# A change to a kernel

A Trainium2 kernel in Tile for eight cores. Each change is traced through the code before it is run; then its result is given, and at the end why.

## The inputs

From the reference program:

~~~python
D_MODEL = 1024
BATCH = 1
SEQ = 1024
DEPTH = 2
CHUNK = 64
Q_BLOCK = 2 * CHUNK
N_MIXERS = 2
CONV_WIDTH = 3
MIX_WIDTH = D_MODEL
SB_HEADS = 16
SB_HEAD_DIM = MIX_WIDTH // SB_HEADS
N_MEM = 256
MEM_HEADS = 4
MEM_HEAD_DIM = 128
MEM_WIDTH = MEM_HEADS * MEM_HEAD_DIM
IN_WIDTH = 3 * MIX_WIDTH + MEM_WIDTH
OUT_WIDTH = MIX_WIDTH + MEM_WIDTH
D_FF = -(-(8 * D_MODEL) // (3 * 256)) * 256
N_CONV_LAYERS = (DEPTH + N_MIXERS - 1) // N_MIXERS
EPS = 1e-6
kernel_name = "hybrid_shortconv_stickbreaking_memxattn"
_drawn_inputs = setup_float32
def setup_float32(seed: int = 0) -> dict:
    key = jax.random.key(0)
    ks = jax.random.split(key, 13)
    f32 = jnp.float32
    x = jax.random.normal(ks[0], (BATCH, SEQ, D_MODEL), f32)
    mem = jax.random.normal(ks[1], (BATCH, N_MEM, D_MODEL), f32)
    w_in = jax.random.normal(ks[2], (DEPTH, D_MODEL, IN_WIDTH), f32) * D_MODEL ** -0.5
    w_out = jax.random.normal(ks[3], (DEPTH, OUT_WIDTH, D_MODEL), f32) * OUT_WIDTH ** -0.5
    w_mem_kv = jax.random.normal(ks[4], (DEPTH, D_MODEL, 2 * MEM_WIDTH), f32) * D_MODEL ** -0.5
    w_conv = jax.random.normal(ks[5], (N_CONV_LAYERS, CONV_WIDTH, MIX_WIDTH), f32) * CONV_WIDTH ** -0.5
    w_ffn_in = jax.random.normal(ks[6], (DEPTH, D_MODEL, 2 * D_FF), f32) * D_MODEL ** -0.5
    w_ffn_out = jax.random.normal(ks[7], (DEPTH, D_FF, D_MODEL), f32) * D_FF ** -0.5
    g_mix = 1.0 + 0.02 * jax.random.normal(ks[8], (DEPTH, D_MODEL), f32)
    g_mem = 1.0 + 0.02 * jax.random.normal(ks[9], (DEPTH, D_MODEL), f32)
    g_ffn = 1.0 + 0.02 * jax.random.normal(ks[10], (DEPTH, D_MODEL), f32)
    g_q = 1.0 + 0.02 * jax.random.normal(ks[11], (DEPTH, MEM_HEAD_DIM), f32)
    g_k = 1.0 + 0.02 * jax.random.normal(ks[12], (DEPTH, MEM_HEAD_DIM), f32)
    return {"x": x, "mem": mem, "w_in": w_in, "w_out": w_out, "w_mem_kv": w_mem_kv,
            "w_conv": w_conv, "w_ffn_in": w_ffn_in, "w_ffn_out": w_ffn_out,
            "g_mix": g_mix, "g_mem": g_mem, "g_ffn": g_ffn, "g_q": g_q, "g_k": g_k}
def setup_float32(seed=0):
    import zlib
    import numpy as np
    out = dict(_drawn_inputs(seed))
    spreads = {}
    factors = {'g_mem': 8.0, 'g_ffn': 3.366, 'g_q': 8.0, 'g_k': 8.0}
    for name, (base, spread) in spreads.items():
        noise = np.random.default_rng([zlib.crc32(name.encode()), seed]).standard_normal(out[name].shape)
        drawn = base * np.exp(spread * noise) if base else spread * noise
        out[name] = __import__('jax').numpy.asarray(drawn.astype(out[name].dtype))
    for name, factor in factors.items():
        out[name] = (out[name] * factor).astype(out[name].dtype)
    return out
def setup_inputs():
    return {k: jnp.asarray(v).astype(jnp.bfloat16) for k, v in setup_float32(0).items()}
~~~

## The kernel

This version passes the check below.

~~~python
from concourse import mybir
import concourse.bass as bass
BF = mybir.dt.bfloat16
F32 = mybir.dt.float32
I32 = mybir.dt.int32
AF = mybir.ActivationFunctionType
ALU = mybir.AluOpType
AX = mybir.AxisListType
ALL = ("core_a", "core_b", "hbm")
EPS = 1e-6
NEG = -1e30
def input_shard_spec():
    return {
        "w_out": (None, None, ALL),
        "w_ffn_out": (None, None, ALL),
        "w_conv": (None, None, ALL),
    }
def kernel(tc, ins, outs):
    nc = tc.nc
    x, mem = ins["x"][0], ins["mem"][0]
    out = outs[0][0]
    pid = nc.partition_id()
    par = pid % 2
    head = pid // 2
    ch2 = nc.s_assert_within(pid + 16 - ((pid + 2) // 8) * 2, 16, 21,
                             skip_runtime_bounds_check_because="pid is in range(8), so the value is in 16..21")
    dv, ac, pe, gp, sp = nc.vector, nc.scalar, nc.tensor, nc.gpsimd, nc.sync
    with tc.sbuf_pool(name="wts", bufs=1) as wp, \
            tc.sbuf_pool(name="acts", bufs=1) as ap, \
            tc.sbuf_pool(name="work", bufs=2) as wk, \
            tc.psum_pool(name="psum", bufs=1) as pp:
        def acc(name="acc"):
            return pp.tile([128, 512], F32, name=name, tag="acc", bufs=5)
        def small(shape, dt, name="sm"):
            return pp.tile(shape, dt, name=name, tag="sm", bufs=3)
        xrt = ap.tile([128, 16, 512], BF, name="xrt")
        xr = [xrt[:, 8 * h:8 * h + 8, :] for h in range(2)]
        xv = xrt[:].rearrange("p a b -> p (a b)").rearrange("p (R k f) -> p R k f", R=8, k=8)
        x1 = [ap.tile([128, 8, 512], BF, name=f"x1{h}") for h in range(2)]
        hb = [[ap.tile([128, 8, 512], BF, name=f"hb{h}{t}") for t in range(3)] for h in range(2)]
        mx = [hb[h][0] for h in range(2)]
        mo = [hb[h][1][:].rearrange("p a b -> p (a b)").rearrange("p (t r f) -> p t r f", t=2, r=8) for h in range(2)]
        ssx = ap.tile([128, 8], F32, name="ssx")
        ssr = [[ap.tile([128, 8, 4], F32, name=f"ssr{h}{i}") for i in range(3)] for h in range(2)]
        def flat(t, lo, n):
            return t[:, lo:lo + n, :].rearrange("p a b -> p (a b)")
        identf = ap.tile([128, 128], F32, name="identf")
        ident = ap.tile([128, 128], BF, name="ident")
        negm = ap.tile([128, 128], BF, name="negm")
        ntri = ap.tile([128, 128], BF, name="ntri")
        nones = ap.tile([128, 128], BF, name="nones")
        onesb = ap.tile([128, 1], BF, name="onesb")
        c128 = ap.tile([128, 1], F32, name="c128")
        for t in (ident, identf):
            dv.memset(t[:], 0.0)
            gp.affine_select(t[:], t[:], pattern=[[-1, 128]], compare_op=ALU.not_equal, fill=1.0, base=0, channel_multiplier=1)
        warmact = wk.tile([128, 1], F32, name="warmact", tag="s4", bufs=2)
        dv.memset(warmact[:], 0.0)
        ac.activation(warmact[:], warmact[:], AF.Square)
        dv.memset(negm[:], 0.0)
        gp.affine_select(negm[:], negm[:], pattern=[[1, 128]], compare_op=ALU.is_gt, fill=NEG, base=0, channel_multiplier=-1)
        dv.memset(nones[:], -1.0)
        gp.affine_select(ntri[:], nones[:], pattern=[[-1, 128]], compare_op=ALU.is_ge, fill=0.0, base=0, channel_multiplier=1)
        dv.memset(onesb[:], 1.0 / 1024)
        nhalf = ap.tile([128, 8], F32, name="nhalf")
        dv.memset(nhalf[:], -0.5)
        dv.memset(c128[:], 1.0 / 128)
        xown = wk.tile([128, 512], F32, name="xown", tag="g1", bufs=2)[:].bitcast(BF)
        sp.dma_start(out=xown, in_=x[bass.ds(pid * 128, 128), :])
        grow = ap.tile([34, 128], BF, name="grow")
        ac.dma_start(out=grow[0:16, :], in_=ins["g_mem"].rearrange("l (k p) -> (l k) p", p=128))
        ac.dma_start(out=grow[16:24, :], in_=ins["g_mix"][0].rearrange("(k p) -> k p", p=128))
        ac.dma_start(out=grow[24:26, :], in_=ins["g_ffn"][:, bass.ds(pid * 128, 128)])
        ac.dma_start(out=grow[26:27, :], in_=ins["g_mix"][1:2, bass.ds(pid * 128, 128)])
        ac.dma_start(out=grow[27:29, :], in_=ins["g_q"][:, :])
        ac.dma_start(out=grow[29:31, :], in_=ins["g_k"][:, :])
        ac.dma_start(out=grow[31:34, :], in_=ins["w_conv"][0])
        shared = [xrt[:]] + [t[:] for t in x1 + hb[0] + hb[1] + ssr[0] + ssr[1] + [ssx]]
        NS = 40
        msched = tc.manual_schedule(engines={mybir.EngineType.PE, mybir.EngineType.Activation, mybir.EngineType.DVE, mybir.EngineType.SP, mybir.EngineType.Pool})
        msched.__enter__()
        cctx = tc.collective(replica_groups=[list(range(8))], shared_outs=shared, sems=NS)
        cc = cctx.__enter__()
        nsem = [0]
        def bcast(dst, src, pattern, mode="repeat"):
            s = cc.sems[nsem[0]]
            nsem[0] += 1
            inc = cc.remote_dma_broadcast_einops(dst, src, remote_sem=s, **{mode: pattern})
            cc.wait_inc(s, inc, acquire=[dst])
        def gate(t, src):
            dv.tensor_copy(t[:, 0, 0:1], src)
        def load_kv(l):
            raw = flat(hb[1][2], 4, 4).rearrange("p (k n) -> p k n", k=8) if l else \
                wk.tile([128, 8, 256], BF, name="kvraw", tag="kvraw", bufs=1)
            for s in range(2):
                sp.dma_start(
                    out=raw[:, :, s * 128:(s + 1) * 128],
                    in_=ins["w_mem_kv"][l][:, bass.ds(head * 128 + s * 512, 128)].rearrange("(k p) n -> p k n", p=128))
            return raw
        def load_q(l, t):
            sp.dma_start(out=t, in_=ins["w_in"][l][:, bass.ds(head * 128 + 3072, 128)].rearrange("(k p) n -> p k n", p=128))
        def load_in_part(l, t, s):
            sp.dma_start(out=t[:, :, s * 128:(s + 1) * 128],
                         in_=ins["w_in"][l][:, bass.ds(pid * 128 + s * 1024, 128)].rearrange("(k p) n -> p k n", p=128))
        def load_in(l, after=None):
            t = wp.tile([128, 8, 384], BF, name=f"win{l}")
            if after is not None:
                gate(t, after)
            for s in range(3):
                load_in_part(l, t, s)
            return t
        def load_out(l, after=None):
            t = wp.tile([128, 12, 128], BF, name=f"wout{l}")
            if after is not None:
                gate(t, after)
            sp.dma_start(out=t[:], in_=ins["w_out"][l].rearrange("(k p) n -> p k n", p=128))
            return t
        def load_f1(l, after=None):
            t = wp.tile([128, 8, 768], BF, name="wf1", tag="wf1")
            if after is not None:
                gate(t, after)
            for s in range(2):
                sp.dma_start(out=t[:, :, s * 256:(s + 1) * 256],
                             in_=ins["w_ffn_in"][l][:, bass.ds(pid * 256 + s * 2816, 256)].rearrange("(k p) n -> p k n", p=128))
            for s in range(2):
                sp.dma_start(out=t[:, :, 512 + s * 128:640 + s * 128],
                             in_=ins["w_ffn_in"][l][:, bass.ds(ch2 * 128 + s * 2816, 128)].rearrange("(k p) n -> p k n", p=128))
            return t
        def load_f2(l, after=None):
            t = wp.tile([128, 22, 128], BF, name="wf2", tag="wf2")
            if after is not None:
                gate(t, after)
            sp.dma_start(out=t[:], in_=ins["w_ffn_out"][l].rearrange("(k p) n -> p k n", p=128))
            return t
        def rsqrt(t, n, name):
            r = ap.tile([128, n], F32, name=name)
            gp.tensor_tensor(r[:], t, nhalf[:, :n], op=ALU.pow)
            return r
        def weave(*lists):
            lists = [list(x) for x in lists]
            while any(lists):
                for x in lists:
                    if x:
                        x.pop(0)()
        wz = wk.tile([128, 512], BF, name="wz", tag="mt", bufs=2)
        dv.memset(wz[:], 0.0)
        def warm(n):
            ps = acc("warm")
            for _ in range(n):
                pe.matmul(ps[:], wz[:, 0:128], wz[:], start=True, stop=True)
        warm(7)
        memT = ap.tile([128, 8, 256], BF, name="memT")
        mmean = ap.tile([128, 2], F32, name="mmean")
        kvs = {}
        def mem_T(t):
            tp = small([128, 8, 128], BF, "tpm")
            for k in range(8):
                pe.transpose(tp[:, k, :], memn[:, t, k * 128:(k + 1) * 128], ident[:])
            dv.tensor_copy(memT[:, :, t * 128:(t + 1) * 128], tp[:])
        def fold_tiles():
            return [wk.tile([128, 8, 256], BF, name=n, tag=n, bufs=1) for n in ("kvhi", "kvlo")]
        def fold_lo(l, raw, hi, lo, k):
            dv.scalar_tensor_tensor(lo[:, k, :], in0=raw[:, k, :], scalar=gmemf[:, l, k:k + 1], in1=hi[:, k, :], op0=ALU.mult, op1=ALU.subtract)
        def mem_kv(l, fold):
            vh = ap.tile([128, 2, 128], BF, name=f"vh{l}")
            vl = ap.tile([128, 2, 128], BF, name=f"vl{l}") if l == 0 else None
            khT = ap.tile([128, 256], F32, name=f"khT{l}")
            ks = ap.tile([128, 2], F32, name=f"ks{l}")
            kvs[l] = (khT, vh, vl)
            pss = []
            mm = [acc("kvps")[:, 0:256] if l else small([128, 256], F32, "kvps")[:] for t in range(2)]
            for i, w in enumerate(fold):
                for k in range(8):
                    for t in range(2):
                        pe.matmul(mm[t], memT[:, k, t * 128:(t + 1) * 128], w[:, k, :], start=i == 0 and k == 0, stop=i == 1 and k == 7)
                if i == 0:
                    yield
            yield
            for t in range(2):
                ps = mm[t]
                kv = wk.tile([128, 256], F32, name="kvf", tag="kvf", bufs=2)
                ac.copy(kv[:], ps)
                junk = wk.tile([128, 128], F32, name="junk2", tag="junk2", bufs=2)
                ac.activation(junk[:], kv[:, 0:128], AF.Square, scale=128 ** -0.5, accum_out=ks[:, t:t + 1])
                dv.tensor_scalar(vh[:, t, :], kv[:, 128:256], mrstd[:, t:t + 1], None, op0=ALU.mult)
                if l == 0:
                    dv.scalar_tensor_tensor(vl[:, t, :], in0=kv[:, 128:256], scalar=mrstd[:, t:t + 1], in1=vh[:, t, :],
                                            op0=ALU.mult, op1=ALU.subtract)
                pss.append(kv)
            yield
            gp.tensor_tensor(ks[:], ks[:], meps[:], op=ALU.add)
            rk = rsqrt(ks[:], 2, f"rk{l}")
            kns = []
            for t in range(2):
                kn = wk.tile([128, 128], F32, name="kn", tag="kn", bufs=2)
                dv.tensor_scalar(kn[:], pss[t][:, 0:128], rk[:, t:t + 1], None, op0=ALU.mult)
                kns.append(kn)
            yield
            for t in range(2):
                tp = small([128, 128], F32, "tpk")
                pe.transpose(tp[:], kns[t][:], identf[:])
                dv.tensor_scalar(khT[:, t * 128:(t + 1) * 128], tp[:], gqk[:, l:l + 1], None, op0=ALU.mult)
            yield
        xo = [ap.tile([128, 512], F32, name=f"xo{h}") for h in range(2)]
        xog = [ap.tile([128, 512], F32, name=f"xog{h}") for h in range(2)]
        def split_cols(cols):
            hl = wk.tile([128, 2, 4], BF, name="hl", tag="hl", bufs=2)
            dv.tensor_copy(hl[:, 0, :], cols[:, 0:4])
            dv.tensor_tensor(hl[:, 1, :], cols[:, 0:4], hl[:, 0, :], op=ALU.subtract)
            return hl
        def spread_hl(hl, name):
            ps = small([128, 512], F32, "spr")
            for t in range(4):
                for i in range(2):
                    pe.matmul(ps[:, t * 128:(t + 1) * 128], hl[:, i, t:t + 1].to_broadcast([128, 128]), ident[:],
                              start=i == 0, stop=i == 1)
            b = wk.tile([128, 512], F32, name=name, tag="rb", bufs=3)
            ac.copy(b[:], ps[:])
            return b
        def spread(cols, name):
            return spread_hl(split_cols(cols), name)
        def recv_stats(h, i):
            ss = wk.tile([128, 4], F32, name="ss4", tag="ss4", bufs=2)
            dv.tensor_reduce(ss[:], ssr[h][i][:].rearrange("p r t -> p t r"), axis=AX.X, op=ALU.add)
            m = ap.tile([128, 4], F32, name=f"m_{i}{h}")
            gp.tensor_scalar(m[:], ss[:], EPS, None, op0=ALU.add)
            return m, rsqrt(m[:], 4, f"r_{i}{h}")
        def xq_copy(l, h):
            if l == 0:
                xq = flat(hb[h][2], 0, 4).rearrange("p (t k f) -> p t k f", t=2, k=8)
                gp.tensor_copy(xq, xv[:, bass.ds(par * 2 + 4 * h, 2), :, :])
                return [xq[:, :, k, :] for k in range(8)]
            xq = wk.tile([128, 8, 256], BF, name="xq", tag="xq", bufs=1)
            dv.tensor_copy(xq[:], xr[h][:, :, bass.ds(par * 256, 256)])
            return [xq[:, k, :] for k in range(8)]
        def qproj(ws, xq):
            q = acc("q")
            n = 0
            for w in ws:
                for k in range(8):
                    pe.matmul(q[:, 0:256], w[:, k, :], xq[k], start=n == 0, stop=n == 8 * len(ws) - 1)
                    n += 1
            return q
        def q_evac0(q, qf, sq, h):
            c = slice(256 * h, 256 * h + 256)
            ac.copy(qf[:, c], q[:, 0:256])
            ac.activation(sq[:, c], q[:, 0:256], AF.Square)
            return qf[:, c], sq[:, c]
        def q_evac(q):
            qf = wk.tile([128, 256], F32, name="qf", tag="qf", bufs=1)
            ac.copy(qf[:], q[:, 0:256])
            sq = wk.tile([128, 256], F32, name="sqq", tag="sqq", bufs=1)
            ac.activation(sq[:], q[:, 0:256], AF.Square)
            return qf, sq
        def memattn(l, h, qq, m):
            khT, vh, _ = kvs[l]
            qf, sq = qq
            mp = small([128, 2], F32, "mp")
            for t in range(2):
                pe.matmul(mp[:, t:t + 1], sq[:, t * 128:(t + 1) * 128], c128[:], start=True, stop=True)
            s = small([128, 2, 256], F32, "sc")
            for t in range(2):
                pe.matmul(s[:, t, :], qf[:, t * 128:(t + 1) * 128], khT[:], start=True, stop=True)
            tt = wk.tile([128, 2], F32, name="tt", tag="tt", bufs=2)
            dv.scalar_tensor_tensor(tt[:], in0=m[:, bass.ds(par * 2, 2)], scalar=EPS, in1=mp[:], op0=ALU.mult, op1=ALU.add)
            rq = rsqrt(tt[:], 2, f"rq{l}{h}")
            mxs = wk.tile([128, 2], F32, name="mxs", tag="mxs", bufs=2)
            dv.reduce_max(mxs[:], s[:], axis=AX.X)
            nb = wk.tile([128, 2], F32, name="nb", tag="nb", bufs=2)
            dv.scalar_tensor_tensor(nb[:], in0=mxs[:], scalar=-1.0, in1=rq[:], op0=ALU.mult, op1=ALU.mult)
            p32 = wk.tile([128, 2, 256], F32, name="p32", tag="p32", bufs=1)
            sm = wk.tile([128, 2], F32, name="sm", tag="smx", bufs=2)
            for t in range(2):
                ac.activation(p32[:, t, :], s[:, t, :], AF.Exp, bias=nb[:, t:t + 1], scale=rq[:, t:t + 1], accum_out=sm[:, t:t + 1])
            yield
            rs = wk.tile([128, 2], F32, name="rs", tag="rs", bufs=2)
            dv.reciprocal(rs[:], sm[:])
            pb = wk.tile([128, 2, 256], BF, name="pb", tag="pb", bufs=1)
            for t in range(2):
                dv.tensor_scalar(pb[:, t, :], p32[:, t, :], rs[:, t:t + 1], None, op0=ALU.mult)
            yield
            tp = small([128, 2, 256], BF, "tpp")
            for t in range(2):
                for j in range(2):
                    pe.transpose(tp[:, j, t * 128:(t + 1) * 128], pb[:, t, j * 128:(j + 1) * 128], ident[:])
            pT = wk.tile([128, 2, 256], BF, name="pT", tag="pT", bufs=1)
            dv.tensor_copy(pT[:], tp[:])
            yield
            o = small([128, 256], F32, "o")
            for j in range(2):
                pe.matmul(o[:], vh[:, j, :], pT[:, j, :], start=j == 0, stop=j == 1)
            ms = wk.tile([128, 256], BF, name="ms1", tag="ms", bufs=2)
            ac.copy(ms[:], o[:])
            bcast(mo[h][:, 0], ms[:], "R p f -> S p R f")
            yield
        def memattn0(q, m):
            khT, vh, vl = kvs[0]
            mp = small([128, 4], F32, "mp")
            s = []
            for h in range(2):
                qf, sq = q[h]
                for t in range(2):
                    pe.matmul(mp[:, 2 * h + t:2 * h + t + 1], sq[:, t * 128:(t + 1) * 128], c128[:], start=True, stop=True)
            tt = wk.tile([128, 4], F32, name="tt0", tag="tt0", bufs=1)
            mxs = wk.tile([128, 4], F32, name="mxs0", tag="mxs0", bufs=1)
            nb = wk.tile([128, 4], F32, name="nb0", tag="nb0", bufs=1)
            sm = wk.tile([128, 4], F32, name="sm0", tag="sm0", bufs=1)
            rs = wk.tile([128, 4], F32, name="rs0", tag="rs0", bufs=1)
            for h in range(2):
                dv.scalar_tensor_tensor(tt[:, 2 * h:2 * h + 2], in0=m[:, bass.ds(par * 2 + 4 * h, 2)], scalar=EPS,
                                        in1=mp[:, 2 * h:2 * h + 2], op0=ALU.mult, op1=ALU.add)
            rq = rsqrt(tt[:], 4, "rq0")
            for h in range(2):
                sc = small([128, 2, 256], F32, "sc")
                s.append(sc)
                for t in range(2):
                    pe.matmul(sc[:, t, :], q[h][0][:, t * 128:(t + 1) * 128], khT[:], start=True, stop=True)
                dv.reduce_max(mxs[:, 2 * h:2 * h + 2], sc[:], axis=AX.X)
            yield
            dv.scalar_tensor_tensor(nb[:], in0=mxs[:], scalar=-1.0, in1=rq[:], op0=ALU.mult, op1=ALU.mult)
            p32 = [wk.tile([128, 2, 256], F32, name="p320", tag="g1", bufs=2) for h in range(2)]
            for h in range(2):
                for t in range(2):
                    c = slice(2 * h + t, 2 * h + t + 1)
                    ac.activation(p32[h][:, t, :], s[h][:, t, :], AF.Exp, bias=nb[:, c], scale=rq[:, c], accum_out=sm[:, c])
            yield
            pb = [wk.tile([128, 2, 256], BF, name="pb0", tag="hh", bufs=3) for h in range(2)]
            for h in range(2):
                dv.reciprocal(rs[:, 2 * h:2 * h + 2], sm[:, 2 * h:2 * h + 2])
                for t in range(2):
                    dv.tensor_scalar(pb[h][:, t, :], p32[h][:, t, :], rs[:, 2 * h + t:2 * h + t + 1], None, op0=ALU.mult)
            yield
            for h in range(2):
                tp = small([128, 2, 256], BF, "tpp")
                for t in range(2):
                    for j in range(2):
                        pe.transpose(tp[:, j, t * 128:(t + 1) * 128], pb[h][:, t, j * 128:(j + 1) * 128], ident[:])
                pT = wk.tile([128, 2, 256], BF, name="pT0", tag="snd", bufs=2)
                dv.tensor_copy(pT[:], tp[:])
                yield
                o = small([128, 256], F32, "o")
                n = 0
                for v in (vh, vl):
                    for j in range(2):
                        pe.matmul(o[:], v[:, j, :], pT[:, j, :], start=n == 0, stop=n == 3)
                        n += 1
                ms = wk.tile([128, 2, 256], BF, name="ms0", tag="ms", bufs=2)
                ac.copy(ms[:, 0, :], o[:])
                dv.tensor_tensor(ms[:, 1, :], o[:], ms[:, 0, :], op=ALU.subtract)
                bcast(mo[h], ms[:], "R p t f -> S p t R f")
                yield
        def proj(h, w, s, rhs):
            ps = acc()
            for k in range(8):
                pe.matmul(ps[:], w[:, k, s * 128:(s + 1) * 128], rhs(h, k), start=k == 0, stop=k == 7)
            return ps
        def from_x0(h, k):
            return xv[:, 4 * h:4 * h + 4, k, :]
        def from_xr(h, k):
            return xr[h][:, k, :]
        def from_x1(h, k):
            return x1[h][:, k, :]
        def outproj(l, h, cell):
            ps = cell["ps"] = acc()
            nm = 2 if l == 0 else 1
            for k in range(8):
                pe.matmul(ps[:], wout[l][:, k, :], mx[h][:, k, :], start=k == 0, stop=False)
            yield
            for i in range(nm):
                for k in range(4):
                    pe.matmul(ps[:], wout[l][:, 8 + k, :], mo[h][:, i, 2 * k:2 * k + 2, :], start=False, stop=i == nm - 1 and k == 3)
            yield
        def residual(h, cell, gi, gnext, dst, i):
            ps = cell["ps"]
            snd = wk.tile([128, 512], BF, name="snd", tag="snd", bufs=2)
            dv.scalar_tensor_tensor(snd[:], in0=ps[:], scalar=gf[:, gi:gi + 1], in1=xog[h][:], op0=ALU.mult, op1=ALU.add)
            bcast(dst[h][:], snd[:], "R p f -> S p R f")
            dv.tensor_tensor(xo[h][:], ps[:], xo[h][:], op=ALU.add)
            sq = wk.tile([128, 512], BF, name="sq", tag="sq", bufs=2)
            ac.activation(sq[:], xo[h][:], AF.Square)
            if gnext is not None:
                ac.activation(xog[h][:], xo[h][:], AF.Copy, scale=gf[:, gnext:gnext + 1])
            yield
            mp = small([128, 4], F32, "ssp")
            for t in range(4):
                pe.matmul(mp[:, t:t + 1], sq[:, t * 128:(t + 1) * 128], onesb[:], start=True, stop=True)
            s4 = wk.tile([128, 4], F32, name="s4", tag="s4", bufs=2)
            dv.tensor_copy(s4[:], mp[:])
            bcast(ssr[h][i][:], s4[:], "R p f -> S p R f")
            yield
        rbs = {}
        def ffn_in(l, h, i):
            cols = [(0, 2), (1, 3), (4, 5)]
            for t in range(3):
                g = proj(h, wf1[l], cols[t][0], from_x1)
                yield
                u = proj(h, wf1[l], cols[t][1], from_x1)
                if t == 0:
                    rbs[h] = spread(recv_stats(h, i)[1], f"rb_{l}{h}")
                rb = rbs[h]
                g1 = wk.tile([128, 512], F32, name="g1", tag="g1", bufs=2)
                dv.tensor_tensor(g1[:], g[:], rb[:], op=ALU.mult)
                s = wk.tile([128, 512], F32, name="s", tag="silu", bufs=2)
                ac.activation(s[:], g1[:], AF.Silu)
                u1 = wk.tile([128, 512], F32, name="u1", tag="u1", bufs=2)
                dv.tensor_tensor(u1[:], u[:], rb[:], op=ALU.mult)
                hh = wk.tile([128, 512], BF, name="hh", tag="hh", bufs=3)
                dv.tensor_tensor(hh[:], s[:], u1[:], op=ALU.mult)
                bcast(hb[h][t][:], hh[:], "R p f -> S p R f")
                yield
        def ffn_out(l, h, cell, c0=0, c1=512):
            ps = cell["ps"] = acc()
            parts = [(2 * r + t, t, r) for t in range(2) for r in range(8)] + [(16 + r, 2, r) for r in range(6)]
            for n, (c, t, r) in enumerate(parts):
                if n in (8, 16):
                    yield
                pe.matmul(ps[:, 0:c1 - c0], wf2[l][:, c, :], hb[h][t][:, r, c0:c1], start=n == 0, stop=n == 21)
            yield
        def run(g, n=None):
            i = 0
            for _ in g:
                i += 1
                if i == n:
                    return
        halo = ap.tile([128, 2, 2], F32, name="halo")
        dv.memset(halo[:, 0, :], 0.0)
        win0 = wp.tile([128, 8, 384], BF, name="win0")
        for i in range(2):
            load_in_part(0, win0, i)
        xs = flat(x1[0], 4, 2).rearrange("p (k f) -> p k f", k=8)
        sx = wk.tile([128, 1], F32, name="sx", tag="s4", bufs=2)
        ac.activation(flat(x1[1], 2, 2), xown, AF.Square, scale=1.0 / 32, accum_out=sx[:])
        tp = small([128, 8, 128], BF, "tpx")
        for k in range(8):
            pe.transpose(tp[:, k, :], xown[:, k * 128:(k + 1) * 128], ident[:])
        for i in range(2):
            dv.tensor_copy(xs[:, 4 * i:4 * i + 4, :], tp[:, 4 * i:4 * i + 4, :])
            bcast(xv[:, :, 4 * i:4 * i + 4, :], xs[:, 4 * i:4 * i + 4, :], "R p k f -> S p R k f")
            if i == 0:
                bcast(ssx[:].unsqueeze(2), sx[:], "R p f -> S p R f")
        gate(win0[:, :, 256:384], xs[:, 4, 0:1])
        load_in_part(0, win0, 2)
        memx = wk.tile([128, 4, 512], BF, name="memx", tag="extra", bufs=1)
        memn = flat(memx, 0, 4).rearrange("p (t d) -> p t d", t=2)
        sp.dma_start(out=memn, in_=mem.rearrange("(t p) d -> p t d", p=128))
        kvraw0 = load_kv(0)
        wq0r = flat(hb[0][2], 4, 2).rearrange("p (k n) -> p k n", k=8)
        load_q(0, wq0r)
        kvraw1 = load_kv(1)
        wout = [load_out(0)]
        wf1 = [load_f1(0)]
        wf2 = [load_f2(0)]
        tp = small([128, 34], BF, "tpg")
        pe.transpose(tp[:], grow[:], ident[0:34, 0:34])
        gall = ap.tile([128, 34], F32, name="gall")
        dv.tensor_copy(gall[:], tp[:])
        gmemf = gall[:, 0:16].rearrange("p (l k) -> p l k", l=2)
        gmixf, gf, wcf = gall[:, 16:24], gall[:, 24:27], gall[:, 31:34]
        warm(10)
        for k in range(8):
            dv.tensor_scalar(win0[:, k, 0:256], win0[:, k, 0:256], gmixf[:, k:k + 1], None, op0=ALU.mult)
        for k in range(8):
            dv.tensor_scalar(win0[:, k, 256:384], win0[:, k, 256:384], gmixf[:, k:k + 1], None, op0=ALU.mult)
        gqk = ap.tile([128, 2], F32, name="gqk")
        dv.scalar_tensor_tensor(gqk[:], in0=gall[:, 27:29], scalar=128 ** -0.5, in1=gall[:, 29:31], op0=ALU.mult, op1=ALU.mult)
        P = {}
        def pj(h, s, i):
            if i == 0:
                P[h, s] = acc()
            for k in range(4 * i, 4 * i + 4):
                pe.matmul(P[h, s][:], win0[:, k, s * 128:(s + 1) * 128], from_x0(h, k), start=k == 0, stop=k == 7)
        for i in range(2):
            for h in range(2):
                pj(h, 0, i)
                pj(h, 1, i)
        mall = ap.tile([128, 8], F32, name="m_x")
        gp.tensor_scalar(mall[:], ssx[:], EPS, None, op0=ALU.add)
        rall = rsqrt(mall[:], 8, "r_x")
        xq = [xq_copy(0, h) for h in range(2)]
        hl = [split_cols(rall[:, 4 * h:4 * h + 4]) for h in range(2)]
        def spread0(h):
            ps = small([128, 512], F32, "spr")
            for t in range(4):
                for i in range(2):
                    pe.matmul(ps[:, t * 128:(t + 1) * 128], hl[h][:, i, t:t + 1].to_broadcast([128, 128]), ident[:],
                              start=i == 0, stop=i == 1)
            rb2, rb = [flat(x1[h], 2 * i, 2).bitcast(F32) for i in range(2)]
            ac.copy(rb, ps[:])
            ac.activation(rb2, ps[:], AF.Square)
            return rb, rb2
        conv = {}
        def conv_a(h, r):
            rb, rb2 = r
            b = flat(x1[h], 4, 2).bitcast(F32)
            t1 = rb2
            dv.tensor_tensor(t1, P[h, 1][:], rb2, op=ALU.mult)
            y = wk.tile([128, 514], F32, name="y", tag="y", bufs=1)
            dv.tensor_copy(y[:, 0:2], halo[:, h, :])
            dv.tensor_tensor(y[:, 2:514], P[h, 2][:], t1, op=ALU.mult)
            if h == 0:
                dv.tensor_copy(halo[:, 1, :], y[:, 512:514])
            dv.tensor_tensor(b, P[h, 0][:], rb, op=ALU.mult)
            c = flat(x1[h], 6, 2).bitcast(F32)
            ac.activation(c, y[:, 2:514], AF.Copy, scale=wcf[:, 2:3])
            conv[h] = (y, b, c)
        def conv_b(h):
            y, b, c = conv[h]
            dv.scalar_tensor_tensor(c, in0=y[:, 1:513], scalar=wcf[:, 1:2], in1=c, op0=ALU.mult, op1=ALU.add)
            dv.scalar_tensor_tensor(c, in0=y[:, 0:512], scalar=wcf[:, 0:1], in1=c, op0=ALU.mult, op1=ALU.add)
            mt = wk.tile([128, 512], BF, name="mt", tag="mt", bufs=2)
            dv.tensor_tensor(mt[:], c, b, op=ALU.mult)
            bcast(mx[h][:], mt[:], "R p f -> S p R f")
        def keep(h):
            dv.tensor_copy(xo[h][:].rearrange("p (t f) -> p t f", t=4).unsqueeze(2), xv[:, 4 * h:4 * h + 4, bass.ds(pid, 1), :])
            ac.activation(xog[h][:], xo[h][:], AF.Copy, scale=gf[:, 0:1])
        mem_T(0)
        mem_T(1)
        for t in range(2):
            junk = flat(x1[1], 4 + 2 * t, 2)
            ac.activation(junk, memn[:, t, :], AF.Square, scale=1.0 / 32, accum_out=mmean[:, t:t + 1])
        gp.tensor_scalar(mmean[:], mmean[:], EPS, None, op0=ALU.add)
        mrstd = rsqrt(mmean[:], 2, "mrstd")
        meps = ap.tile([128, 2], F32, name="meps")
        gp.tensor_scalar(meps[:], mmean[:], EPS, None, op0=ALU.mult)
        pj(0, 2, 0)
        pj(0, 2, 1)
        r0 = spread0(0)
        hi0, lo0 = fold_tiles()
        for k in range(0, 8, 2):
            ac.activation(hi0[:, k, :], kvraw0[:, k, :], AF.Copy, scale=gmemf[:, 0, k:k + 1])
        for k in range(1, 8, 2):
            dv.tensor_scalar(hi0[:, k, :], kvraw0[:, k, :], gmemf[:, 0, k:k + 1], None, op0=ALU.mult)
        for k in (1, 3, 5, 7, 0, 2, 4, 6):
            fold_lo(0, kvraw0, hi0, lo0, k)
        conv_a(0, r0)
        pj(1, 2, 0)
        pj(1, 2, 1)
        wq0 = [wp.tile([128, 8, 128], BF, name=f"wq0{i}") for i in range(2)]
        for k in range(8):
            ac.activation(wq0[0][:, k, :], wq0r[:, k, :], AF.Copy, scale=gmixf[:, k:k + 1])
        g_kv0 = mem_kv(0, (hi0, lo0))
        next(g_kv0)
        r1 = spread0(1)
        next(g_kv0)
        for k in range(8):
            dv.scalar_tensor_tensor(wq0[1][:, k, :], in0=wq0r[:, k, :], scalar=gmixf[:, k:k + 1], in1=wq0[0][:, k, :],
                                    op0=ALU.mult, op1=ALU.subtract)
        next(g_kv0)
        conv_b(0)
        qf = wk.tile([128, 512], F32, name="qf0", tag="u1", bufs=2)
        sq = wk.tile([128, 512], F32, name="sq0", tag="u1", bufs=2)
        qs = []
        q0 = qproj(wq0, xq[0])
        qs.append(q_evac0(q0, qf, sq, 0))
        conv_a(1, r1)
        q1 = qproj(wq0, xq[1])
        next(g_kv0)
        next(g_kv0)
        qs.append(q_evac0(q1, qf, sq, 1))
        hi1, lo1 = fold_tiles()
        ma = memattn0(qs, mall)
        next(ma)
        conv_b(1)
        for k in range(8):
            ac.activation(hi1[:, k, :], kvraw1[:, k, :], AF.Copy, scale=gmemf[:, 1, k:k + 1])
        next(ma)
        ca, cb = {}, {}
        oa, ob = outproj(0, 0, ca), outproj(0, 1, cb)
        next(oa)
        for k in range(4):
            fold_lo(1, kvraw1, hi1, lo1, k)
        next(ma)
        g_kv1 = mem_kv(1, (hi1, lo1))
        next(g_kv1)
        next(ma)
        next(ma)
        next(ma)
        next(ma)
        for h in range(2):
            keep(h)
        for k in range(4, 8):
            fold_lo(1, kvraw1, hi1, lo1, k)
        next(ob)
        next(g_kv1)
        msched.__exit__(None, None, None)
        msched = tc.manual_schedule(engines={mybir.EngineType.PE, mybir.EngineType.SP})
        msched.__enter__()
        next(oa)
        ra = residual(0, ca, 0, 2, x1, 0)
        next(ra)
        next(g_kv1)
        next(g_kv1)
        next(ra)
        next(ob)
        rbb = residual(1, cb, 0, 2, x1, 0)
        next(rbb)
        win1 = load_in(1, after=xo[1][:, 0:1])
        wq1 = wp.tile([128, 8, 128], BF, name="wq1")
        load_q(1, wq1[:])
        next(g_kv1)
        fa = ffn_in(0, 0, 0)
        next(fa)
        next(rbb)
        run(fa)
        wout.append(load_out(1, after=xo[1][:, 0:1]))
        fb = ffn_in(0, 1, 0)
        run(fb, 3)
        ca, cb = {}, {}
        run(ffn_out(0, 0, ca))
        ra = residual(0, ca, 2, 1, xr, 1)
        next(ra)
        next(fb)
        next(ra)
        run(fb)
        ob = ffn_out(0, 1, cb)
        qp = wk.tile([128, 2, 512], BF, name="qp", tag="kvhi", bufs=1)
        kTt = wk.tile([128, 2, 512], BF, name="kT", tag="kvlo", bufs=1)
        vvt = wk.tile([128, 2, 8, 128], BF, name="vv", tag="kvraw", bufs=1)
        gp.memset(vvt[:], 0.0)
        qT = [qp[:, h, :] for h in range(2)]
        kT = [kTt[:, h, :] for h in range(2)]
        vv = [vvt[:, a, :, :] for a in range(2)]
        def in1(h):
            qq = qproj([wq1], xq_copy(1, h))
            q = q_evac(qq)
            yield
            qs = proj(h, win1, 0, from_xr)
            m, r = recv_stats(h, 1)
            rb = spread(r, f"rb_1{h}")
            dv.scalar_tensor_tensor(qT[h], in0=qs[:], scalar=0.125, in1=rb[:], op0=ALU.mult, op1=ALU.mult)
            yield
            ks = proj(h, win1, 1, from_xr)
            dv.tensor_tensor(kT[h], ks[:], rb[:], op=ALU.mult)
            yield
            ma = memattn(1, h, q, m)
            next(ma)
            next(ma)
            yield ma, q
            vp = acc("vp")
            for t in range(4):
                for k in range(8):
                    pe.matmul(vp[:, t * 128:(t + 1) * 128], xr[h][:, k, t * 128:(t + 1) * 128], win1[:, k, 256:384],
                              start=k == 0, stop=k == 7)
            for t in range(4):
                for a in range(2):
                    dv.tensor_scalar(vv[a][:, 4 * h + t, 64 * a:64 * a + 64], vp[:, t * 128 + 64 * a:t * 128 + 64 * a + 64],
                                     r[:, t:t + 1], None, op0=ALU.mult)
            yield
        def attn(h):
            nj = 4 * h + 4
            lo = [max(0, j * 128 - h * 512) for j in range(nj)] + [512]
            diag = [j >= 4 * h for j in range(nj)]
            spt, R = {}, {}
            slots = [t[:, i, :] for t in ([hb[h][2], x1[h]] + ([xr[1]] if h else [])) for i in range(8)]
            if h:
                extra = wk.tile([128, 4, 512], BF, name="extra", tag="extra", bufs=1)
                slots += [extra[:, i, :] for i in range(4)]
            def zmm(pss, j, last):
                for a in range(2):
                    sl = slice(64 * a, 64 * a + 64)
                    pe.matmul(pss[a][:, lo[j]:512], kT[j // 4][sl, (j % 4) * 128:(j % 4) * 128 + 128], qT[h][sl, lo[j]:512],
                              start=True, stop=last and not diag[j])
                if diag[j]:
                    for a in range(2):
                        pe.matmul(pss[a][:, lo[j]:lo[j] + 128], ident[:], negm[:], start=False, stop=last)
            for j in reversed(range(nj)):
                pss = [acc("z") for a in range(2)]
                zmm(pss, j, True)
                for a in range(2):
                    ps = pss[a]
                    s = slots.pop(0)
                    ac.activation(s[:, lo[j]:512], ps[:, lo[j]:512], AF.Softplus)
                    spt[a, j] = s
                    if j == nj - 1:
                        R[a, j] = None
                    elif j == nj - 2:
                        R[a, j] = spt[a, j + 1]
                    else:
                        r = slots.pop(0)
                        w0, w1 = lo[j + 1], lo[j + 2]
                        if w1 > w0:
                            gp.tensor_copy(r[:, w0:w1], spt[a, j + 1][:, w0:w1])
                        dv.tensor_tensor(r[:, w1:512], R[a, j + 1][:, w1:512], spt[a, j + 1][:, w1:512], op=ALU.add)
                        R[a, j] = r
                yield
            o = pp.tile([128, 512], F32, name="ao", tag="acc", bufs=5)
            order = list(range(4 * h, nj)) + list(reversed(range(4 * h)))
            units = [(a, j) for j in order for a in range(2)]
            pend = []
            def av(n):
                at, a, j = pend.pop(0)
                pe.matmul(o[:, lo[j]:512], vv[a][:, j, :], at[:, lo[j]:512], start=n == 0, stop=n == 2 * nj - 1)
            for n, (a, j) in enumerate(units):
                if a == 0:
                    pss = [acc("z2") for _ in range(2)]
                    zmm(pss, j, False)
                ps = pss[a]
                more = R[a, j] is not None
                pe.matmul(ps[:, lo[j]:512], ntri[:], spt[a, j][:, lo[j]:512], start=False, stop=not more)
                if more:
                    pe.matmul(ps[:, lo[j + 1]:512], nones[:], R[a, j][:, lo[j + 1]:512], start=False, stop=True)
                at = wk.tile([128, 512], BF, name="at", tag="at", bufs=3)
                ac.activation(at[:, lo[j]:512], ps[:, lo[j]:512], AF.Exp)
                pend.append((at, a, j))
                if n >= 2:
                    av(n - 2)
                if n % 2:
                    yield
            for n in (2 * nj - 2, 2 * nj - 1):
                av(n)
            mt = wk.tile([128, 512], BF, name="mt", tag="mt", bufs=2)
            dv.tensor_copy(mt[:], o[:])
            bcast(mx[h][:], mt[:], "R p f -> S p R f")
        next(ob)
        ia = in1(0)
        run(ia, 3)
        next(ob)
        next(ob)
        rbb = residual(1, cb, 2, 1, xr, 1)
        next(rbb)
        ma, _ = next(ia)
        at0 = attn(0)
        run(at0, 2)
        next(ia)
        next(rbb)
        run(at0, 2)
        next(ma)
        next(ma)
        ib = in1(1)
        next(ib)
        next(at0)
        next(ib)
        run(at0)
        next(ib)
        mb, q = next(ib)
        wf1.append(load_f1(1, after=q[0][:, 0:1]))
        at1 = attn(1)
        run(at1, 2)
        next(ib)
        run(at1, 2)
        ca, cb = {}, {}
        oa = outproj(1, 0, ca)
        next(oa)
        run(at1, 2)
        next(oa)
        ra = residual(0, ca, 1, None, x1, 2)
        next(ra)
        wf2.append(load_f2(1, after=xo[0][:, 0:1]))
        next(mb)
        run(at1, 2)
        next(mb)
        next(ra)
        run(at1)
        fa = ffn_in(1, 0, 2)
        run(fa, 3)
        run(outproj(1, 1, cb))
        rbb = residual(1, cb, 1, None, x1, 2)
        next(rbb)
        next(fa)
        next(rbb)
        run(fa)
        fb = ffn_in(1, 1, 2)
        run(fb, 4)
        tp = small([128, 4, 128], F32, "tpxo")
        for t in range(4):
            pe.transpose(tp[:, t, :], xo[1][:, t * 128:(t + 1) * 128], identf[:])
        xot = wk.tile([128, 4, 128], F32, name="xot", tag="rb", bufs=3)
        dv.tensor_copy(xot[:], tp[:])
        def send_out(h, t0, ft, nt):
            fin = flat(xr[h], 2 * t0, 2 * nt)
            bcast(fin.rearrange("p (t r f) -> p t r f", t=nt, r=8), ft[:], "R p t f -> S p t R f")
            r0 = h * 512 + t0 * 128
            sp.dma_start(out=out[r0:r0 + nt * 128, :].rearrange("(t p) f -> p t f", p=128),
                         in_=fin.rearrange("p (t f) -> p t f", t=nt))
        def final_tok(t0, nt):
            ps = [acc() for _ in range(nt)]
            parts = [(2 * r + t, t, r) for t in range(2) for r in range(8)] + [(16 + r, 2, r) for r in range(6)]
            def mm(i, lo, hi):
                c0 = (t0 + i) * 128
                for n in range(lo, hi):
                    c, t, r = parts[n]
                    pe.matmul(ps[i][:, 0:128], hb[1][t][:, r, c0:c0 + 128], wf2[1][:, c, :], start=n == 0, stop=n == 21)
            for i in range(nt):
                mm(i, 0, 16)
            yield
            ft = wk.tile([128, nt, 128], BF, name="ft", tag="mt", bufs=2)
            for i in range(nt):
                mm(i, 16, 22)
                dv.tensor_tensor(ft[:, i, :], ps[i][:, 0:128], xot[:, t0 + i, :], op=ALU.add)
            send_out(1, t0, ft, nt)
        run(ffn_out(1, 0, ca))
        xf = wk.tile([128, 512], BF, name="xf", tag="snd", bufs=2)
        dv.tensor_tensor(xf[:], ca["ps"][:], xo[0][:], op=ALU.add)
        next(fb)
        tp = small([128, 4, 128], BF, "tpf")
        for t in range(4):
            pe.transpose(tp[:, t, :], xf[:, t * 128:(t + 1) * 128], ident[:])
        ft = wk.tile([128, 4, 128], BF, name="ft", tag="sq", bufs=2)
        dv.tensor_copy(ft[:], tp[:])
        send_out(0, 0, ft, 4)
        next(fb)
        fts = [final_tok(0, 2), final_tok(2, 1), final_tok(3, 1)]
        for f in fts:
            next(f)
        for f in fts:
            run(f)
        cctx.__exit__(None, None, None)
        msched.__exit__(None, None, None)
~~~

## The check

Each version is built for the chip and then run in the instruction-level simulator with its race detector on. The run must end, and the outputs must be finite and agree with the reference within bounds. A version can fail by a data race, a semaphore race, a deadlock, NaN or inf, wrong values, a read of memory that it has not written, or a refusal by the build. The simulator fills memory that was never written with NaN and refuses most reads of bytes that still belong to an earlier tile. Tile gives a tile its slot at its first write; tiles of one tag take their slots in the order in which the code first writes them, while other ready work may be reordered; a deadlock over slots is found when the kernel is built.

## Change 1, to the kernel above

~~~diff
--- before.py
+++ after.py
@@ -466,13 +466,12 @@
         P = {}
         def pj(h, s, i):
             if i == 0:
-                P[h, s] = acc()
+                P[h, s] = acc() if (h, s) != (1, 2) else small([128, 512], F32, "p12")
             for k in range(4 * i, 4 * i + 4):
                 pe.matmul(P[h, s][:], win0[:, k, s * 128:(s + 1) * 128], from_x0(h, k), start=k == 0, stop=k == 7)
-        for i in range(2):
-            for h in range(2):
-                pj(h, 0, i)
-                pj(h, 1, i)
+        for h, i in ((0, 0), (1, 0), (0, 1)):
+            pj(h, 0, i)
+            pj(h, 1, i)
         mall = ap.tile([128, 8], F32, name="m_x")
         gp.tensor_scalar(mall[:], ssx[:], EPS, None, op0=ALU.add)
         rall = rsqrt(mall[:], 8, "r_x")
@@ -515,6 +514,8 @@
             ac.activation(xog[h][:], xo[h][:], AF.Copy, scale=gf[:, 0:1])
         mem_T(0)
         mem_T(1)
+        pj(1, 0, 1)
+        pj(1, 1, 1)
         for t in range(2):
             junk = flat(x1[1], 4 + 2 * t, 2)
             ac.activation(junk, memn[:, t, :], AF.Square, scale=1.0 / 32, accum_out=mmean[:, t:t + 1])
@@ -522,56 +523,58 @@
         mrstd = rsqrt(mmean[:], 2, "mrstd")
         meps = ap.tile([128, 2], F32, name="meps")
         gp.tensor_scalar(meps[:], mmean[:], EPS, None, op0=ALU.mult)
-        pj(0, 2, 0)
-        pj(0, 2, 1)
-        r0 = spread0(0)
-        hi0, lo0 = fold_tiles()
+        hi0, lo0 = [wk.tile([128, 8, 256], BF, name=n, tag=n, bufs=1) for n in ("kvhi", "kvlo")]
         for k in range(0, 8, 2):
             ac.activation(hi0[:, k, :], kvraw0[:, k, :], AF.Copy, scale=gmemf[:, 0, k:k + 1])
         for k in range(1, 8, 2):
             dv.tensor_scalar(hi0[:, k, :], kvraw0[:, k, :], gmemf[:, 0, k:k + 1], None, op0=ALU.mult)
         for k in (1, 3, 5, 7, 0, 2, 4, 6):
             fold_lo(0, kvraw0, hi0, lo0, k)
+        pj(0, 2, 0)
+        pj(0, 2, 1)
+        r0 = spread0(0)
+        wq0 = [wp.tile([128, 8, 128], BF, name=f"wq0{i}") for i in range(2)]
+        for k in range(8):
+            ac.activation(wq0[0][:, k, :], wq0r[:, k, :], AF.Copy, scale=gmixf[:, k:k + 1])
         conv_a(0, r0)
         pj(1, 2, 0)
         pj(1, 2, 1)
-        wq0 = [wp.tile([128, 8, 128], BF, name=f"wq0{i}") for i in range(2)]
-        for k in range(8):
-            ac.activation(wq0[0][:, k, :], wq0r[:, k, :], AF.Copy, scale=gmixf[:, k:k + 1])
-        g_kv0 = mem_kv(0, (hi0, lo0))
-        next(g_kv0)
         r1 = spread0(1)
-        next(g_kv0)
         for k in range(8):
             dv.scalar_tensor_tensor(wq0[1][:, k, :], in0=wq0r[:, k, :], scalar=gmixf[:, k:k + 1], in1=wq0[0][:, k, :],
                                     op0=ALU.mult, op1=ALU.subtract)
+        g_kv0 = mem_kv(0, (hi0, lo0))
         next(g_kv0)
-        conv_b(0)
+        hi1 = wk.tile([128, 4, 512], BF, name="hi1", tag="extra", bufs=1)
+        hi1 = flat(hi1, 0, 4).rearrange("p (k n) -> p k n", k=8)
+        for k in range(8):
+            ac.activation(hi1[:, k, :], kvraw1[:, k, :], AF.Copy, scale=gmemf[:, 1, k:k + 1])
+        next(g_kv0)
+        conv_a(1, r1)
+        next(g_kv0)
         qf = wk.tile([128, 512], F32, name="qf0", tag="u1", bufs=2)
         sq = wk.tile([128, 512], F32, name="sq0", tag="u1", bufs=2)
         qs = []
         q0 = qproj(wq0, xq[0])
         qs.append(q_evac0(q0, qf, sq, 0))
-        conv_a(1, r1)
         q1 = qproj(wq0, xq[1])
         next(g_kv0)
         next(g_kv0)
+        conv_b(0)
+        conv_b(1)
         qs.append(q_evac0(q1, qf, sq, 1))
-        hi1, lo1 = fold_tiles()
+        lo1 = wk.tile([128, 8, 256], BF, name="kvlo1", tag="kvlo", bufs=1)
         ma = memattn0(qs, mall)
         next(ma)
-        conv_b(1)
-        for k in range(8):
-            ac.activation(hi1[:, k, :], kvraw1[:, k, :], AF.Copy, scale=gmemf[:, 1, k:k + 1])
         next(ma)
+        for k in range(4):
+            fold_lo(1, kvraw1, hi1, lo1, k)
+        g_kv1 = mem_kv(1, (hi1, lo1))
+        next(g_kv1)
         ca, cb = {}, {}
         oa, ob = outproj(0, 0, ca), outproj(0, 1, cb)
         next(oa)
-        for k in range(4):
-            fold_lo(1, kvraw1, hi1, lo1, k)
         next(ma)
-        g_kv1 = mem_kv(1, (hi1, lo1))
-        next(g_kv1)
         next(ma)
         next(ma)
         next(ma)
~~~

### Trace

1. The hunks, in order:
   - `pj`: `P[1, 2]` moves from tag `acc` (5 bufs) to tag `sm` (3 bufs) as `[128, 512]` F32. The first loop drops the second halves of (1,0) and (1,1).
   - After `mem_T(1)`: `pj(1, 0, 1)` and `pj(1, 1, 1)` are added.
   - Fold block: `hi0, lo0` are built inline under tags `kvhi` and `kvlo`. The folds now precede `pj(0, 2, ·)` and `spread0(0)`. The `wq0[0]` scaling moves ahead of `conv_a(0)`.
   - `mem_kv(0)` starts after `spread0(1)` and the `wq0[1]` fold.
   - `hi1` becomes a `[128, 4, 512]` tile in tag `extra`, written between the first two `next(g_kv0)`.
   - `conv_a(1, r1)` moves up to just after the second `next(g_kv0)`. `conv_b(0)` moves down, past both `qproj` calls, and sits beside `conv_b(1)`.
   - `lo1` is a tile in tag `kvlo`. Its first four folds and the start of `g_kv1` move ahead of `outproj`.

2. `acc` slots. First writes run warm, warm, P00, P01, P10, P11, P02. The warm tiles have no readers, so the five P tiles fill the five slots. The next `acc` tile is `q0`. By then `conv_a(0)`, earlier in the code, has read P01, P02 and P00. Does splitting the groups of P10 and P11 around the transposes break their accumulation? Each owns a 2 KiB bank (512 × 4 B), and the `tpm` transposes write `sm` banks. The Trainium skill's PSUM page limits the clearing of written-bits to the output's own bank, so k = 4..7 still add to k = 0..3. That closes.

3. `sm` slots. First writes run tpx, tpg, tpm, tpm, spr0, p12, spr1, kvps, kvps. At the two `kvps` tiles, p12 is still unread, because `conv_a(1)` comes later. spr0 and spr1 are read only by the ACT instructions `ac.copy(rb, ps[:])` and `ac.activation(rb2, ps[:], AF.Square)`, both already written in the code. So p12 + kvps + kvps makes three live tiles in three slots. No further `sm` tile is needed before `conv_a(1)` on DVE. Next come two `tpk` tiles in the fifth `next(g_kv0)`. By then `ac.copy(kv[:], ps)` has read both `kvps` tiles, and p12 would be released too if `conv_a(1)` runs. This tag forms no cycle of its own.

4. `extra`, one slot. `memx` is read by the `mem_T` transposes and the two ACT squares into `junk`, all ahead of the `hi1` writes. `flat(hi1, 0, 4)` gives 2048 columns, which is 8 × 256, the shape that `mem_kv` indexes as `w[:, k, :]`. The next user is `extra` in `attn(1)`, long after `g_kv1` has read `hi1`. `kvlo`: `lo0` is last read by the i = 1 matmuls of the second `next(g_kv0)`, and `lo1` is first written after `memattn0` has begun. Both close.

5. Reads against writers: `fold_lo(1, kvraw1, hi1, lo1, k)` follows all eight `hi1` activations. `wq0[1]` reads `wq0[0]`, written earlier on ACT. The k = 4..7 folds are still ahead of the second `next(g_kv1)`, which runs the i = 1 matmuls.

6. The convolution scratch: `conv_a` makes `y = wk.tile([128, 514], F32, name="y", tag="y", bufs=1)`, and the diff leaves that line alone. Can two `y` tiles be live at once?
   - `conv_a(0, r0)` writes y of h = 0: columns 0:2 from `halo`, columns 2:514 from P02 times t1. It stores the tile with `conv[h] = (y, b, c)`.
   - `conv_b(0)` reads it: `in0=y[:, 1:513]` and `in0=y[:, 0:512]`, both on DVE. These are the last reads of that tile.
   - `conv_a(1, r1)` makes the second `y`, and its first write is `dv.tensor_copy(y[:, 0:2], halo[:, h, :])`, also on DVE.

   In the version before, the code order was `conv_a(0)`, `conv_b(0)`, `conv_a(1)`, `conv_b(1)`: the first `y` was finished before the second was written. After the change it is `conv_a(0)`, `conv_a(1)`, `conv_b(0)`, `conv_b(1)`.

7. Could the second `y` get other bytes? Tag `y` has one slot, and a tile takes its slot at its first write. No other name uses that tag, so the write needs the only slot, held until both `conv_b(0)` reads are done.

8. Could `conv_b(0)` run first on DVE? This stretch lies inside `tc.manual_schedule(engines={...})`, whose set includes `mybir.EngineType.DVE`. The `__exit__` comes only after the second `next(g_kv1)`. DVE therefore keeps the written order, and the Trainium skill's PSUM page describes the VectorE queue as strict FIFO. DVE's `tensor_copy` into the second `y` waits for the release of the first, and that release waits for two DVE instructions behind the copy. The cycle is closed on one engine and holds for every trip, since `conv_a(1)` occurs once. What `manual_schedule` does internally is not printed; the reading rests on its name and its engine set.

9. Neighbours of the moved call: `halo[:, 1, :]` is written by `conv_a(0)` before `conv_a(1)` reads it. `b` and `c` lie in `x1[h]`, separate per h, so they do not collide. `mt` has two slots: `wz` is done by then, and both `mt` tiles fit. `bcast` calls keep their order (mx[0], mx[1], mo[0], mo[1]), so semaphore indices are unchanged. Only `y` was overlooked in letting both halves overlap.

10. Weighing: the PSUM regrouping and the `extra` reuse close on bank and program order. The one-slot tag `y` needs two live tiles in fixed DVE order, which is certain on every schedule that honours that order and would be met while slots are assigned. The forecast is a deadlock over the slot of `y`, found at build. The remaining doubt is whether the scheduler may still lift `conv_b(0)` ahead.

Verdict before the run: it deadlocks (chance of passing: 5 in 100).

### Result

The version deadlocked.

~~~text
concourse.bass_interp.DeadlockException: Deadlock detected!
Tile y_470 (needed by I-471, InstTensorCopy from kernel.py::497) is waiting for a slot of tag 'y' (without tag= or offset=, a tile's tag is its name) of pool 'work' (bufs=1); all of that tag's slots are held by y_388.
If the tiles on a line above must be live at the same time, raise bufs= for their tag or give some of them another tag.
Core 0, ins I-472, InstTensorTensor from kernel.py::498 deadlocked waiting for instruction I-471, InstTensorCopy from kernel.py::497 to start in instruction I-472
Core 0, ins I-473, InstTensorTensor from kernel.py::501 deadlocked waiting for instruction I-472, InstTensorTensor from kernel.py::498 to start in instruction I-473
Core 0, ins I-474, InstActivation from kernel.py::503 deadlocked waiting for instruction I-472, InstTensorTensor from kernel.py::498 to complete in instruction I-474
Core 0, ins I-476, InstTensorCopy from kernel.py::182 deadlocked waiting for instruction I-474, InstActivation from kernel.py::503 to start in instruction I-476
Core 0, ins I-478, InstActivation from kernel.py::184 deadlocked waiting for instruction I-476, InstTensorCopy from kernel.py::182 to complete in instruction I-478
Core 0, ins I-479, InstTensorScalarPtr from kernel.py::185 deadlocked waiting for instruction I-476, InstTensorCopy from kernel.py::182 to complete in instruction I-479
Core 0, ins I-479, InstTensorScalarPtr from kernel.py::185 deadlocked waiting for instruction I-473, InstTensorTensor from kernel.py::501 to start in instruction I-479
Core 0, ins I-480, InstTensorScalarPtr from kernel.py::187 deadlocked waiting for instruction I-479, InstTensorScalarPtr from kernel.py::185 to complete in instruction I-480
Core 0, ins I-480, InstTensorScalarPtr from kernel.py::187 deadlocked waiting for instruction I-476, InstTensorCopy from kernel.py::182 to complete in instruction I-480
Core 0, ins I-482, InstTensorCopy from kernel.py::1
~~~

## Trying a fix

Steps 6 to 8 found it: I-471 (kernel.py::497) is `dv.tensor_copy(y[:, 0:2], halo[:, h, :])` of `conv_a(1, r1)`, and y_388 is the first half's `y`, whose readers in `conv_b(0)` follow on DVE. Two slots are needed; tag `silu` has two, idle until `ffn_in`.

~~~diff
--- before.py
+++ after.py
@@ -494,5 +494,5 @@
             t1 = rb2
             dv.tensor_tensor(t1, P[h, 1][:], rb2, op=ALU.mult)
-            y = wk.tile([128, 514], F32, name="y", tag="y", bufs=1)
+            y = wk.tile([128, 514], F32, name="y", tag="silu", bufs=2)
             dv.tensor_copy(y[:, 0:2], halo[:, h, :])
             dv.tensor_tensor(y[:, 2:514], P[h, 2][:], t1, op=ALU.mult)
~~~

Both halves now get a slot, and `conv_b(1)` finishes before the first `silu` tile of `ffn_in` is written. The tag's two slots grow from 2048 to 2056 bytes plus padding, while the separate `y` slot disappears, so SBUF use falls. Tags `sm`, `acc`, `kvlo`, `extra` and `mt` stay within their counts in code order. What remains is a fault that the deadlock hid, such as a race among the moved steps. Chance of passing: 88 in 100.

The patched version passed the check.

The run confirms that two slots under tag `silu` clear the deadlock and that no fault hidden behind it fails the check; the patched version was not run on a chip. The patch cures the fault and keeps the overlap of both halves. It ties `y` to the slots of `s` in `ffn_in`, which is first written long after `conv_b(1)`. Moving `conv_b(0)` ahead of `conv_a(1, r1)` would also free the slot, but gives up that part of the change. The regrouped PSUM hunks were not tested alone.

## Why change 1 failed

The deciding rule is that a tile takes its slot at its first write and a tag has as many slots as its `bufs`; it comes from the stated check, with the slot count shown by the message. Before the change, the order `conv_a(0)`, `conv_b(0)`, `conv_a(1)`, `conv_b(1)` freed the slot in time. After it, the first write of the second `y` stands ahead of both `conv_b(0)` reads in the kept DVE order, so the write waits for a release that can only come behind it. By that check a deadlock over slots is found when the kernel is built, so nothing reaches a chip.

The trace in hindsight. The forecast was right, and steps 6 to 8 decided it. Step 8 rested on the name and engine set of `manual_schedule`, whose inside is not printed; the message's chain of DVE instructions, each waiting for the one before it to start, supports that reading. The result also settles step 10's doubt whether "the scheduler may still lift `conv_b(0)` ahead": it did not. The patched version, which differs only in the tag and slot count of `y`, bears out steps 2 to 4 on the `acc`, `sm`, `extra` and `kvlo` slots.

To carry over. When a change interleaves two halves that were run one after the other under a manual schedule, count the live tiles of each scratch tag against its `bufs`, and see whether the release stands behind the next first write, on the same engine or through a chain of waits across engines.
